# A change to a kernel

A Trainium2 kernel in raw Bass. Each change is traced through the code before it is run; then its result is given, and at the end why.

## The inputs

From the reference program:

~~~python
D_MODEL = 1024
BATCH = 1
SEQ = 256
DEPTH = 2
CTX_LEN = 256
GRID_W = 64
W_A = D_MODEL // 4
A_GROUPS = 4
A_CHUNK = 128
W_B = D_MODEL // 4
CONV_W = 3
HEAD_DIM = 64
W_C = D_MODEL // 2
N_HEADS = W_C // HEAD_DIM
N_KV = 2
WINDOW = 128
BLOCK = 128
MIX_WIDTH = W_A + W_B + W_C
ROPE_BASE = 10000.0
QUARTER = HEAD_DIM // 4
ATTN_SCALE = HEAD_DIM ** -0.5
EPS = 1e-6
SPLITS = (W_A, 2 * W_A, 2 * W_A + W_B, 2 * W_A + 2 * W_B, 2 * W_A + 3 * W_B,
          2 * W_A + 3 * W_B + W_C, 2 * W_A + 3 * W_B + W_C + N_KV * HEAD_DIM)
KV_START = 2 * W_A + 3 * W_B + W_C
IN_COLS = KV_START + 2 * N_KV * HEAD_DIM
N_EXPERTS = 16
N_GROUPS = 4
EXPERTS_PER_GROUP = N_EXPERTS // N_GROUPS
TOP_K = 2
D_EXPERT = 512
kernel_name = "hybrid_parallel_mixer_diffusion_trunk"
_drawn_inputs = setup_inputs
def setup_inputs(seed: int = 0) -> dict:
    key = jax.random.key(seed)
    ks = jax.random.split(key, 24)
    f32 = jnp.float32
    def nrm(k, shape, s):
        return jax.random.normal(k, shape, f32) * s
    return {
        "x": nrm(ks[0], (BATCH, SEQ, D_MODEL), 1.0),
        "c": nrm(ks[1], (BATCH, D_MODEL), 1.0),
        "ctx": nrm(ks[2], (BATCH, CTX_LEN, D_MODEL), 1.0),
        "c_ctx": nrm(ks[3], (D_MODEL,), 1.0),
        "w_mod": nrm(ks[4], (DEPTH, D_MODEL, 6 * D_MODEL), 0.5 * D_MODEL ** -0.5),
        "b_mod": nrm(ks[5], (DEPTH, 6 * D_MODEL), 0.02),
        "norm1_g": 1.0 + nrm(ks[6], (DEPTH, D_MODEL), 0.02),
        "norm2_g": 1.0 + nrm(ks[7], (DEPTH, D_MODEL), 0.02),
        "w_in": nrm(ks[8], (DEPTH, D_MODEL, IN_COLS), D_MODEL ** -0.5),
        "gmlp_g": 1.0 + nrm(ks[9], (DEPTH, W_A), 0.02),
        "w_s": nrm(ks[10], (DEPTH, A_GROUPS, A_CHUNK, A_CHUNK), A_CHUNK ** -0.5),
        "b_s": nrm(ks[11], (DEPTH, A_GROUPS, A_CHUNK), 0.02),
        "conv_w": nrm(ks[12], (DEPTH, CONV_W, W_B), CONV_W ** -0.5),
        "attn_sink": nrm(ks[13], (DEPTH, N_HEADS), 0.5),
        "w_out": nrm(ks[14], (DEPTH, MIX_WIDTH, D_MODEL), MIX_WIDTH ** -0.5),
        "router_w": nrm(ks[15], (D_MODEL, N_EXPERTS), D_MODEL ** -0.5),
        "router_b": nrm(ks[16], (N_EXPERTS,), 0.01),
        "w_gate": nrm(ks[17], (DEPTH, N_EXPERTS, D_MODEL, D_EXPERT), D_MODEL ** -0.5),
        "w_up": nrm(ks[18], (DEPTH, N_EXPERTS, D_MODEL, D_EXPERT), D_MODEL ** -0.5),
        "w_down": nrm(ks[19], (DEPTH, N_EXPERTS, D_EXPERT, D_MODEL), D_EXPERT ** -0.5),
        "final_g": 1.0 + nrm(ks[20], (D_MODEL,), 0.02),
    }
def setup_inputs(seed=0):
    import zlib
    import numpy as np
    out = dict(_drawn_inputs(seed))
    spreads = {}
    factors = {'gmlp_g': 6.049, 'b_s': 8.0, 'attn_sink': 21.756, 'final_g': 8.779}
    for name, (base, spread) in spreads.items():
        noise = np.random.default_rng([zlib.crc32(name.encode()), seed]).standard_normal(out[name].shape)
        drawn = base * np.exp(spread * noise) if base else spread * noise
        out[name] = __import__('jax').numpy.asarray(drawn.astype(out[name].dtype))
    for name, factor in factors.items():
        out[name] = (out[name] * factor).astype(out[name].dtype)
    return out
~~~

## The kernel

This version passes the check below. Parts that the changes do not touch are left out, as marked.

~~~python
from contextlib import ExitStack
import numpy as np
import concourse.bass as bass
from concourse import mybir
F32 = mybir.dt.float32
I32 = mybir.dt.int32
U32 = mybir.dt.uint32
ALU = mybir.AluOpType
ACT = mybir.ActivationFunctionType
AX = mybir.AxisListType.X
P = 128
MB = 1 << 20
# ... lines 13 to 15 left out
SLOTS = 32
# ... lines 17 to 43 left out
    before = (np.arange(n_experts)[None, :] < np.arange(n_experts + 1)[:, None]).reshape(1, -1)
    return np.concatenate([i < j, np.ones((P, P)), np.tile(before, (P, 1))], axis=1).astype(np.float32)
class Stage:
    def __init__(self, sem, total):
        self.sem, self.total = sem, total
    def at(self, layer, n):
        return layer * self.total + n
# ... lines 51 to 61 left out
        self.eng, self.sem, self.n = eng, sem, 0
# ... lines 63 to 66 left out
    def link(self, ins):
        self.eng.wait_ge(self.sem, self.inc(ins))
# ... lines 69 to 71 left out
def hybrid_trunk(nc, x, c, ctx, c_ctx, w_mod, b_mod, norm1_g, norm2_g, w_in, gmlp_g, w_s, b_s,
                 conv_w, attn_sink, w_out, router_w, router_b, w_gate, w_up, w_down, final_g,
                 consts, rconsts, out):
    DEPTH, D, _ = w_mod.shape
# ... lines 76 to 81 left out
    W_C = NH * HD
# ... lines 83 to 88 left out
    SCALE = HD ** -0.5
# ... lines 90 to 92 left out
    NX, NALL = 2, 4
    MODW = 6 * D
    NTILE = 2 * NALL * P // SLOTS + 2 * NE + 4
    AHEAD = P // SLOTS
    Q = D // AHEAD
# ... lines 98 to 104 left out
    NLAST = 3
    YZ = (2 * NE - NLAST) * SLOTS // P
# ... lines 107 to 109 left out
    with es:
        def sb(name, shape, dt=F32):
            return es.enter_context(nc.sbuf_tensor(name, shape, dt))
        def sem(name):
            return es.enter_context(nc.semaphore(name))
# ... lines 115 to 118 left out
        ysort = nc.dram_tensor("y_by_expert", [(NTILE + NLAST) * SLOTS, D], F32).ap()
        SLOT = 2 * KD * FE + KF * D
        big = sb("weight_ring", [P, RING * SLOT])
        xres = sb("residual", [P, NALL, D])
        ybuf = sb("conv_y", [P, D])
        vbuf = sb("gmlp_v", [P, D])
        qkbuf = sb("qk_tokens", [P, NALL * (W_C + 256) + NALL * P])
# ... lines 126 to 148 left out
        wtk = sb("gate_weights", [P, 2, NALL])
# ... lines 150 to 153 left out
        def gate_half(l, e, n, hf):
            if l + 1 == DEPTH and isinstance(e, int) and e == 2:
                apart = xres[:, NX:NALL, :].rearrange("p t n -> p (t n)") if hf == 0 else qtbuf[:, 2048:4096]
# ... lines 157 to 164 left out
        def up_rows(l, e, n, k0, k1):
            if l + 1 == DEPTH and isinstance(e, int) and e == 2 + RING and k1 <= HK:
                return xres[:, 0:NX, :].rearrange("p t n -> p (t n)").rearrange("p (k f) -> p k f", k=HK)[:, k0:k1, :]
# ... lines 168 to 182 left out
        def scale2(l, s):
            return work(l, 2048 * s, 1024) if NT[l] == NALL else qkbuf[:, 2048:3072]
# ... lines 185 to 188 left out
        def xt_high(l, t):
            a = 512 * t if NT[l] == NALL else 1024 + 512 * t
            return qkbuf[:, a:a + 512]
        def router_scaled(l, s):
            two = qkbuf[:, 2048:2304] if NT[l] == NALL else work(l, 12032, 256)
# ... lines 194 to 233 left out
            return big[:, 4096:6144] if pair == LATE else work(0, 10240, 2048)
        def ybuf2(t, k):
            if t < NX:
                return slot(1, 10240 + 1024 * t, 1024)
            if t == NALL - 1:
                return qtbuf[:, 3072:4096]
            a = 4096 + 1024 * (2 * t + k)
            return big[:, a:a + 1024]
        def ylow(t):
            return slot(1, KD * (W_C + KV2) + 1024 * t, 1024)
        rt0 = 8192
        def chosen_experts(l):
            return work(l, rt0 + 896, (NALL + 1) * NE)
        QW = W_C + 256
        qk = qkbuf[:, 0:NALL * QW].rearrange("p (t n) -> p t n", t=NALL)
        vv = qkbuf[:, NALL * QW:NALL * QW + NALL * P].rearrange("p (t n) -> p t n", t=NALL)
        vt = vbuf[:, :].rearrange("p (t n) -> p t n", t=NALL)
        yc = ybuf[:, :].rearrange("p (j t) -> p j t", j=2)
        rows = qtbuf[:, 0:P]
        ws_raw = qtbuf[:, P:P + 512].rearrange("p (h q) -> p h q", h=A_GROUPS)
        qT = qtbuf[:, 0:2048].rearrange("p (b t) -> p b t", b=4)
        kT = qtbuf[:, 2048:3072].rearrange("p (v t) -> p v t", v=NKV)
        inv_rows = qtbuf[:, 3072:3584].rearrange("p (h d) -> p h d", h=NH)
        inv_cols = qtbuf[:, 3584:4096]
        probt = [qkbuf[:, i * 1024:(i + 1) * 1024].rearrange("p (r k q) -> p r k q", r=2, k=4) for i in range(2)]
        h2 = qtbuf[:, :].rearrange("p (t n) -> p t n", t=NALL)
        hrow = [qkbuf[:, (4 + i) * Q:(5 + i) * Q] for i in range(2)]
# ... lines 261 to 267 stand in the diff
        place_diag = qkbuf[:, 0:512]
        gate_diag = qkbuf[:, 1024:1536]
        hits = qkbuf[:, 1024:1536].rearrange("p (k t) -> p k t", k=2)
        slots_equal = qkbuf[:, 1024:1792].rearrange("p (k t s) -> p k t s", k=2, t=NALL)
        onehot = qkbuf[:, 640:704].rearrange("p (t s) -> p t s", t=NX)
        equal = qkbuf[:, 704:832].rearrange("p (k t s) -> p k t s", k=2, t=NX)
        ones = qkbuf[:, 832:960]
        place_rows = qkbuf[:, 2304:2816].rearrange("p (k t) -> p k t", k=2)
        gate_rows = qkbuf[:, 2816:3328].rearrange("p (k t) -> p k t", k=2)
        spread = qkbuf[:, 3328:3584]
        late_equal = qkbuf[:, 2560:2560 + 4 * NLAST * SLOTS].rearrange("p (k t s) -> p k t s", k=2, t=NX)
        late_onehot = qkbuf[:, 0:2 * NLAST * SLOTS].rearrange("p (t s) -> p t s", t=NX)
        late_spread = [qkbuf[:, 2560 + 256 * i:2816 + 256 * i] for i in range(NLAST)]
        halves, late_from, late_by = (mrow[:, 448 + i:449 + i] for i in range(3))
        late_pos = mrow[:, 456:456 + 2 * NALL].rearrange("p (k t) -> p k t", k=2)
        late_moved = mrow[:, 464:464 + 2 * NX].rearrange("p (k t) -> p k t", k=2)
        late_rows = mrow[:, 472:472 + 2 * NX].bitcast(I32).rearrange("p (k t) -> p k t", k=2)
        g2q = ybuf[:, 0:Q]
        place = mt[:, 30:31]
        def late_turned(i):
            return pb[6 + i // 2][:, (i % 2) * 256:(i % 2) * 256 + 256]
        def late_tile(i):
            return slice((NTILE + i) * SLOTS, (NTILE + i + 1) * SLOTS)
        def final_x(t):
            return sums[:, :].rearrange("p (j t n) -> p t j n", j=AHEAD, t=NX)[:, t]
        def quarters_of(ap):
            return ap.rearrange("p (j n) -> p j n", j=AHEAD)
# ... lines 295 to 382 left out
        GATE, UP, DOWN = (0, 2), (1, 3), (4, 5)
        s_we = [[sem(f"s_expert_{r}_{i}") for i in range(6)] for r in range(RING)]
        def weights_at(l, r, use):
            return (l * len(range(r, NE, RING)) + use) * 16
        s_pick = Stage(sem('s_first_rows_chosen'), 2)
        s_first = Stage(sem('s_first_rows_picked'), 4)
        s_hrow = [sem(f's_hrow_{i}') for i in range(2)]
        s_hT = lsem('s_hT')
        s_gu = lsem('s_gateup')
        s_si = lsem('s_silu')
        s_a = lsem('s_a')
        s_aT = lsem('s_aT')
        s_d = lsem('s_down')
        s_y = lsem('s_y')
        s_yd = [sem(f's_ystored_{i}') for i in range(2)]
        s_oh = sem('s_tile_onehot')
        s_pk = sem('s_tile_rows_picked')
        s_diag = Stage(sem('s_last_onehot_then_diagonals'), 1)
        s_bc = Stage(sem('s_last_onehot_turned_then_token_rows'), 3)
        s_bcA = Stage(sem('s_last_spread_then_token_rows_copied'), 3)
        s_sp = sem('s_spread_matrix')
        s_sum = sem('s_tile_summed')
        s_begun = Stage(sem('s_last_tiles_summed_read_then_sums_begun'), 3)
        s_ch = sem('s_dve_tile_chain')
        s_g2q = sem('s_g2_quarters')
        s_g2 = Stage(sem("s_g2"), 32)
# ... lines 409 to 415 stand in the diff
        s_fin = sem('s_final')
        s_out = sem('s_out')
        s_r1, s_r2, s_vs, s_rv = (Stage(sem(n), 4) for n in ("s_root1", "s_root2", "s_vsum", "s_rootv"))
        s_rf = sem("s_root_final")
        s_yz = sem("s_ysort_rest")
        s_pl = sem("s_pool_chain")
        s_dv = sem("s_dve_chain")
        def proj_jobs(l):
            if l == 0:
                jobs = [("q", t, "A") for t in range(NT[l])] + [("kv", t, "V") for t in range(NALL)]
            else:
                jobs = [job for t in range(NALL) for job in ([("q", t, "A")] if t < NT[l] else []) + [("kv", t, "V")]]
            jobs += [("v", t, "A") for t in range(NT[l])]
            jobs += [("c", j, "A") for j in range(2)] + [("z", j, "V") for j in range(2)]
            jobs += [("u", j, "A") for j in range(2)] + [("b", j, "A") for j in range(2)]
            return jobs
        win_at = {"q": 0, "kv": W_C, "v": W_C + KV2, "c": W_C + KV2 + W_A, "z": W_C + KV2 + W_A + W_B,
                  "u": W_C + KV2 + W_A + 2 * W_B, "b": W_C + KV2 + 2 * W_A + 2 * W_B}
        def job_bank(l, n):
            return pb[n % 4 if n < len(proj_jobs(l)) - 2 else n - (len(proj_jobs(l)) - 2)]
        def bank_user(l, n):
            return n - 4 if n < len(proj_jobs(l)) - 2 else n - 2
        def turned_with(l, n):
            t = n - (len(proj_jobs(l)) - 7)
            return t if 0 <= t < NALL else None
        CHUNK_JOBS = {0: 4, 1: 5, 2: 6, 3: 7, 6: 8, 8: 9, 10: 10, 11: 11, 12: 12, 13: 13, 14: 14, 15: 15}
# ... lines 442 to 494 left out
        def _(sp):
# ... lines 496 to 570 left out
            sp.dma_start(xres[:, 0:NX, :], x.rearrange("a (t p) d -> p (a t) d", p=P)).then_inc(s_x[0], 16)
# ... lines 572 to 578 left out
            sp.dma_start(xres[:, NX:NALL, :], ctx.rearrange("a (t p) d -> p (a t) d", p=P)).then_inc(s_x[1], 16)
# ... lines 580 to 585 left out
            for l in range(DEPTH):
# ... lines 587 to 607 left out
                sp.dma_start(vbuf[:, :], norm2_g[l].partition_broadcast(P)).then_inc(s_a2.sem, 16)
# ... lines 609 to 644 left out
                if early:
                    sp.wait_ge(s_begun.sem, s_begun.at(l, 1))
# ... lines 647 to 649 left out
                if l + 1 < DEPTH:
                    for s in range(NT[l] // 2):
                        sp.dma_start(vbuf[:, :] if s == 0 else ybuf[:, :], mod_part(l, s, 5)).then_inc(s_g2.sem, 16)
                else:
                    for j in range(AHEAD):
                        sp.dma_start(g2q[j * SLOTS:(j + 1) * SLOTS, :],
                                     mod_d[l, 0, 5 * D + j * Q:5 * D + (j + 1) * Q].partition_broadcast(SLOTS)).then_inc(s_g2q, 16)
                    sp.dma_start(vbuf[:, :], final_g.partition_broadcast(P)).then_inc(s_fg, 16)
# ... lines 658 to 713 left out
        def _(pool):
# ... lines 715 to 728 left out
            for l in range(DEPTH):
# ... lines 730 to 745 left out
                if l == 0:
# ... lines 747 to 753 left out
                    for n in range(YZ, NZ):
                        pool.dma_start(ysort[n * P:(n + 1) * P, :], zeros).then_inc(s_yz, 16)
# ... lines 756 to 762 left out
                if l + 1 == DEPTH:
# ... lines 764 to 766 left out
                    nc.gpsimd.memset(ysb[0], 0.0).then_inc(s_y[l], 1)
# ... lines 768 to 778 left out
                pairs = pool.value_load(tab[l][0:1, NE + 1:NE + 2], min_val=NE - 2, max_val=NTILE // 2 - 4)
                with pool.Fori(0, pairs) as n:
                    for i in range(2):
                        pool.wait_ge(s_hT[l], n * 2 + (3 + i))
                        for q in range(AHEAD):
                            pool.dma_start(hrow[i][q * SLOTS:(q + 1) * SLOTS, :],
                                           hsort[bass.ds((n * 2 + (AHEAD + i)) * SLOTS, SLOTS), q * Q:(q + 1) * Q]).then_inc(s_hrow[i], 16)
                load_rows(pool, l + 1)
                load_small(pool, l + 1)
                def row_of(k, t):
                    return posi[:, k, t:t + 1] if t < NX else late_rows[:, k, t - NX:t - NX + 1]
                def stored(t):
                    return ysort[0:NTILE * SLOTS, :] if t < NX else ysort
                def gather_lower(t):
                    pool.indirect_dma_start(
                        out=ylow(t), out_offset=None, in_=stored(t),
                        in_offset=bass.IndirectOffsetOnAxis(ap=row_of(0, t).bitcast(U32), axis=0)).then_inc(s_ylow[t] if t < NX else s_ylowc, 16)
                def gather_upper(t):
                    pool.indirect_dma_start(
                        out=ybuf2(t, 1), out_offset=None, in_=stored(t),
                        in_offset=bass.IndirectOffsetOnAxis(ap=row_of(1, t).bitcast(U32), axis=0)).then_inc(s_yup[t], 16)
                last = (NE - 1 + l) % RING
                pool.wait_ge(s_we[last][3], weights_at(l, last, (NE - 1) // RING + 1))
                for i in range(2):
                    pool.wait_ge(s_yd[i], pairs * 64 + (64 if i == 0 else 0))
                pl.passed()
                for t in range(NX):
                    gather_lower(t)
                    gather_upper(t)
                pool.wait_ge(s_y[l], pairs * 2 + 5)
# ... lines 809 to 816 stand in the diff
                    gather_lower(t)
                    gather_upper(t)
                    if t == NX:
                        pool.wait_ge(s_ss.sem, s_ss.at(l + 1, 1))
                        inv_root(st[:, 1, 0:1], st[:, 0, 0:1], D).then_inc(s_r1.sem, 1)
            for t in range(NX):
                pool.wait_ge(s_ssf, t + 1)
                inv_root(st[:, 1, t:t + 1], st[:, 0, t:t + 1], D).then_inc(s_rf, 1)
        @block.scalar
        def _(act):
            def copy_mod(pair):
                act.wait_ge(s_modpe, pe_steps(pair))
                if pair >= 1:
                    act.wait_ge(s_modt, n_turned(pair))
                if n_stored(pair) > 0:
                    act.wait_ge(s_modw, 32 * n_stored(pair))
                nc.scalar.copy(mrow[:, :], mod_bank(pair)[:, :]).then_inc(s_mh, 1)
            def columns1(l, t):
                act.wait_ge(s_ta.sem, s_ta.at(l, 2 * t + 1))
                bank, s = h1_bank(l, t, 0), t // NX
                if l == 0 and t < NX:
                    ins = nc.scalar.copy(ht(l)[:, 0:HK, t * P:(t + 1) * P], bank[:, :].rearrange("p (k t) -> p k t", k=HK))
                else:
                    for k in range(HK):
                        ins = nc.scalar.activation(ht(l)[:, k, t * P:(t + 1) * P], bank[:, k * P:(k + 1) * P], ACT.Identity,
                                                   scale=a1t[:, s, k:k + 1], bias=sht[:, s, k:k + 1])
# ... lines 843 to 850 left out
            def scale_low(l, t):
                act.wait_ge(s_ylowc, 64)
                nc.scalar.activation(ylow(t), ylow(t), ACT.Copy, scale=wtk[:, 0, t:t + 1]).then_inc(s_yl.sem, 1)
# ... lines 854 to 856 left out
            for l in range(DEPTH):
                for t in range(NX if l == 0 else NALL):
# ... lines 859 to 864 left out
                    nc.scalar.activation(hr(l, t % 2), xres[:, t, :], ACT.Square, accum_out=st[:, 0, t:t + 1]).then_inc(s_ss.sem, 1)
# ... lines 866 to 874 left out
                if l == 0:
# ... lines 876 to 879 left out
                    for k in range(HK):
                        h = ht(l)[:, k, 0:NX * P]
                        nc.scalar.activation(h, h, ACT.Identity, scale=a1t[:, 0, k:k + 1], bias=sht[:, 0, k:k + 1]).then_inc(s_hmA, 1)
                    act.wait_ge(s_x[1], 16)
                    for t in range(NX, NALL):
                        act.wait_ge(s_ta.sem, s_ta.at(l, 2 * (t - 1)))
                        nc.scalar.activation(hr(l, t % 2), xres[:, t, :], ACT.Square, accum_out=st[:, 0, t:t + 1]).then_inc(s_ss.sem, 1)
# ... lines 887 to 907 left out
                def exps(i):
# ... lines 909 to 915 left out
                    for r in range(2):
                        h = 2 * b + r
                        nc.scalar.activation(prob(l, i % 2)[:, r, 0:n], score_pair(i)[:, r, 0:n], ACT.Exp, bias=nmx[:, u % 2, h:h + 1],
                                             scale=SCALE, accum_out=rsum[:, u % 2, h:h + 1]).then_inc(s_ex.sem, 1)
# ... lines 920 to 976 left out
                for n in range(1, 2 * NT[l]):
# ... lines 978 to 990 left out
                    if t >= 0:
                        act.wait_ge(s_ox.sem, s_ox.at(l, NT[l] + t + 1))
                        nc.scalar.activation(h2[:, t, :], xres[:, t, :], ACT.Square, accum_out=st[:, 2, t:t + 1]).then_inc(s_ss2.sem, 1)
# ... lines 994 to 996 left out
                def silu(T):
                    act.wait_ge(s_gu[l], T + 1)
                    nc.scalar.activation(sg, gate_bank(l)[0:2 * SLOTS, 0:Q], ACT.Silu).then_inc(s_si[l], 1)
# ... lines 1000 to 1003 left out
                    act.wait_ge(s_route.sem, s_route.at(l, TAB_AT[l]))
                    total = act.value_load(tab[l][0:1, NE:NE + 1], min_val=NE, max_val=NTILE - 8)
                    with act.Fori(0, total) as T:
                        silu(T)
                    continue
                act.sem_inc(s_y[l], 1)
                act.wait_ge(s_yz, 16 * (NZ - YZ))
                def store_rows(T, i, stored):
                    act.wait_ge(s_d[l], T + 1)
                    if stored is not None:
                        act.wait_ge(s_yd[i], stored * 64)
                    nc.scalar.copy(ysb[i], down_bank(l)[:, 0:Q]).then_inc(s_y[l], 1)
                    act.wait_ge(s_y[l], T + 2)
                    tile_rows = slice(T * SLOTS, (T + 1) * SLOTS) if isinstance(T, int) else bass.ds(T * SLOTS, SLOTS)
                    for q in range(AHEAD):
                        act.dma_start(ysort[tile_rows, q * Q:(q + 1) * Q], ysb[i][q * SLOTS:(q + 1) * SLOTS, :]).then_inc(s_yd[i], 16)
                silu(0)
                for T in range(1, AHEAD):
                    silu(T)
                    store_rows(T - 1, (T - 1) % 2, None if T < 3 else 1)
                act.wait_ge(s_tot.sem, s_tot.at(l, 1))
                pairs = act.value_load(tab[l][0:1, NE + 1:NE + 2], min_val=NE - 2, max_val=NTILE // 2 - 4)
                with act.Fori(0, pairs - 1) as n:
                    for i in range(2):
                        silu(n * 2 + (4 + i))
                        store_rows(n * 2 + (3 + i), 1 - i, n + (1 + i))
                for i in range(NLAST):
# ... lines 1031 to 1048 stand in the diff
                act.wait_ge(s_sum, total + 1)
                nc.scalar.activation(quarters_of(hr(l, t)), final_x(t), ACT.Square, accum_out=st[:, 0, t:t + 1]).then_inc(s_ssf, 1)
        @block.tensor
        def _(pe):
            pe.wait_ge(s_const, 16)
            pe.wait_ge(s_cvec, 32)
            pe.transpose(pb[0][:, 0:16], work(0, 9216, 128)[0:16, :], ident[0:16, 0:16]).then_inc(s_ctp, 1)
            def modulate(m):
                pair, c = m // 4, m % 4
                pe.wait_ge(s_wm[c], 16 * (pair + 1))
                if c == 0 and pair >= 2:
                    pe.wait_ge(s_mh, pair - 1)
                    pe.wait_ge(s_modtc, n_turned(pair - 1))
                for k in range(2):
                    if m == FIRST - 1 and k == 1:
                        pe.wait_ge(s_wm_half, 16)
                    for j in range(4):
                        mm = pe.matmul(mod_bank(pair)[32 * j:32 * j + 32, :], sct[:, 2 * c + k, :], wmodbuf(m)[:, k, j * MH:(j + 1) * MH],
                                       start=(c == 0 and k == 0), stop=(c == 3 and k == 1), tile_position=(0, 32 * j))
                mm.then_inc(s_modpe, 1)
            def sum_partials(pair):
                pe.wait_ge(s_acc, dve_chunk(4 * pair) + 4)
                pe.wait_ge(s_mh, pair - 1)
                pe.wait_ge(s_modtc, n_turned(pair - 1))
                one = cst[:, C_COUNT + 1:C_COUNT + 2]
                for j in range(4):
                    mm = pe.matmul(mod_bank(pair)[32 * j:32 * j + 1, :], one, partial(pair)[:, j * MH:(j + 1) * MH],
                                   start=True, stop=True, tile_position=(0, 32 * j))
# ... lines 1077 to 1082 left out
            for l in range(DEPTH):
# ... lines 1084 to 1136 left out
                def score(i):
# ... lines 1138 to 1143 left out
                    for r in range(2):
                        a = 64 * r
                        mm = pe.matmul(score_pair(i)[:, r, 0:n], qT[a:a + 64, b, t * P:(t + 1) * P], kT[a:a + 64, b // 2, k0:k0 + n],
                                       start=True, stop=True, tile_position=(a, 0))
                    mm.then_inc(s_sc.sem, 1)
                def gates():
# ... lines 1150 to 1152 left out
                    for j in range(2):
                        for t in range(NT[l]):
                            for r in range(2):
                                h = 2 * j + r
                                mm = pe.matmul(pb[6 + j][64 * r:64 * r + 64, t * P:(t + 1) * P], vt[:, t, h * 64:(h + 1) * 64], wst[:, h, :],
                                               start=True, stop=True, tile_position=(0, 64 * r))
# ... lines 1159 to 1175 left out
                            pe.wait_ge(s_pV.sem, s_pV.at(l, evacuated(J, user + 1, "V")))
# ... lines 1177 to 1223 left out
                def values(i):
# ... lines 1225 to 1229 left out
                        pe.wait_ge(s_ptV.sem, s_ptV.at(l, pt_done(l, i, "V")))
# ... lines 1231 to 1235 left out
                    for k in range(n // P):
                        for r in range(2):
                            mm = pe.matmul(pb[u % 2][64 * r:64 * r + 64, b * P:(b + 1) * P], vv[:, k0 // P + k, v0:v0 + HD], probt[i % 2][:, r, k, :],
                                           start=(k == 0), stop=(k == n // P - 1), tile_position=(0, 64 * r))
# ... lines 1240 to 1271 left out
                def turn_low(t):
# ... lines 1273 to 1275 left out
                    for k in range(HK):
                        mm = pe.transpose(pb[6 + t % 2][:, k * P:(k + 1) * P], xres[:, t, k * P:(k + 1) * P], ident)
                    mm.then_inc(s_xp.sem, 1)
                def turn_high(t):
# ... lines 1280 to 1284 left out
                    for k in range(HK):
                        mm = pe.transpose(pb[4 + t % 2][:, k * P:(k + 1) * P], xres[:, t, (HK + k) * P:(HK + k + 1) * P], ident)
# ... lines 1287 to 1296 left out
                def partial_logits(hf, t):
# ... lines 1298 to 1303 left out
                    for k in range(HK):
                        mm = pe.matmul(pb[0][32 * k:32 * k + NE, P:2 * P], router_scaled(l, t // NX)[:, hf * HK + k, :],
                                       (xt_low, xt_high)[hf](l, t)[:, k * P:(k + 1) * P], start=True, stop=True, tile_position=(0, 32 * k))
# ... lines 1307 to 1345 left out
                def start_sums(j):
                    mm = pe.matmul(pb[2 + j][:, :].rearrange("p (t n) -> p t n", t=NX), ident, xres[:, 0:NX, j * Q:(j + 1) * Q],
                                   start=True, stop=False)
                    if j == AHEAD - 1:
                        mm.then_inc(s_begun.sem, 1)
# ... lines 1351 to 1362 left out
                def gate_up(T, n, use, first):
# ... lines 1364 to 1366 left out
                    for k in range(KD):
# ... lines 1368 to 1370 left out
                        for g in range(4):
                            w, f = (gate_half(l, n - l, n, k // HK)[:, k % HK, :], up_rows(l, n - l, n, k, k + 1)[:, 0, :])[g // 2], (g % 2) * P
                            mm = pe.matmul(gate_bank(l)[32 * g:32 * g + 32, 0:Q].rearrange("p (c f) -> p c f", c=2), hTe[:, k * SLOTS:(k + 1) * SLOTS],
                                           w.rearrange("p (c f) -> p c f", c=2)[:, :, f:f + P], start=(k == 0), stop=(k == KD - 1), tile_position=(0, 32 * g))
                    mm.then_inc(s_gu[l], 1)
                def down(T, n, use, first):
                    pe.wait_ge(s_aT[l], T + 1)
                    pe.wait_ge(s_y[l], T + 1)
                    for k in range(KF):
                        if first and k % 2 == 0:
                            arrived(n, 4 + k // 2, use)
                        for g in range(4):
                            mm = pe.matmul(down_bank(l)[32 * g:32 * g + 32, 0:Q], aTe[:, k * SLOTS:(k + 1) * SLOTS],
                                           wdown(n)[:, k, g * Q:(g + 1) * Q], start=(k == 0), stop=(k == KF - 1), tile_position=(0, 32 * g))
                    mm.then_inc(s_d[l], 1)
                def spread_last_tiles():
                    pe.wait_ge(s_diag.sem, s_diag.at(l, 1))
                    for i in range(NLAST):
                        for t in range(NX):
                            for j in range(AHEAD):
                                mm = pe.matmul(late_turned(i)[32 * j:32 * j + 32, t * P:(t + 1) * P], late_onehot[:, t, i * SLOTS:(i + 1) * SLOTS], ident,
                                               start=True, stop=True, tile_position=(0, 32 * j))
                        mm.then_inc(s_bc.sem, 1)
                def add_late(t, tiles):
                    for i in tiles:
                        pe.wait_ge(s_bcA.sem, s_bcA.at(l, i + 1))
# ... lines 1397 to 1403 stand in the diff
                    with pe.Fori(lo + 1, hi) as T:
                        gate_up(T, n, use, False)
                        down(T - 1, n, use, True)
                def first_tile_index(e):
                    return pe.value_load(tab[l][0:1, e:e + 1], min_val=e, max_val=NTILE - 8)
                def pick(T):
                    pe.wait_ge(s_oh, T + 1)
                    for t in range(NX):
                        if isinstance(T, int) and t == NX - 1:
                            pe.wait_ge(s_h2.sem, s_h2.at(l, NT[l]))
                        for j in range(AHEAD):
                            mm = pe.matmul(pb[6][32 * j:32 * j + 32, 0:Q], onehot[:, t, :], h2[:, t, j * Q:(j + 1) * Q],
                                           start=(t == 0), stop=(t == NX - 1), tile_position=(0, 32 * j))
                    mm.then_inc(s_pk, 1)
                def add_to_sums(T, last):
                    pe.wait_ge(s_sp, T + 2)
                    pe.wait_ge(s_y[l], T + 2)
                    for t in range(NX):
                        for j in range(AHEAD):
                            mm = pe.matmul(pb[2 + j][:, t * Q:(t + 1) * Q], spread[32 * j:32 * j + 32, t * P:(t + 1) * P], ysb[0][32 * j:32 * j + 32, :],
                                           start=False, stop=last and t == NX - 1, tile_position=(32 * j, 0))
                    mm.then_inc(s_sum, 1)
                def token_rows(i, diag):
                    pe.wait_ge(s_diag.sem, s_diag.at(l, i + 1))
                    pe.matmul(pb[7 if i == 0 else 0][:, :], ones, diag, start=True, stop=True).then_inc(s_bc.sem, 1)
                if l + 1 == DEPTH:
# ... lines 1430 to 1453 left out
                def pick_first(T):
                    pe.wait_ge(s_pick.sem, s_pick.at(l, 1 if T == 0 else 2))
                    for t in range(NT[l]):
                        if T == 0 and t == NT[l] - 1:
                            pe.wait_ge(s_h2.sem, s_h2.at(l, NT[l]))
                        for j in range(AHEAD):
                            mm = pe.matmul(pick_bank(T)[32 * j:32 * j + 32, 0:Q], picked[:, t, T * SLOTS:(T + 1) * SLOTS], h2[:, t, j * Q:(j + 1) * Q],
                                           start=(t == 0), stop=(t == NT[l] - 1), tile_position=(0, 32 * j))
# ... lines 1462 to 1478 left out
                add_late(0, range(NLAST - 1))
# ... lines 1480 to 1482 left out
                add_late(0, range(NLAST - 1, NLAST))
                pe.wait_ge(s_begun.sem, s_begun.at(l, 2))
                add_late(1, range(NLAST))
        @block.vector
        def _(dve):
# ... lines 1488 to 1490 left out
            def rows1(l, t):
# ... lines 1492 to 1494 left out
                V.tensor_scalar(hr(l, t % 2), xres[:, t, :], st[:, 1, t:t + 1], None, ALU.mult).then_inc(s_hr.sem, 1)
# ... lines 1496 to 1512 left out
                ins.then_inc(s_acc, 1)
            def layer_columns(l):
                dve.wait_ge(s_rowsp.sem, s_rowsp.at(l, 1))
                link(V.tensor_copy(mt[:, 0:N_ROWS], small_bank(l, 0)[:, 0:N_ROWS]))
                both = lambda a: mt[:, a:a + KD].unsqueeze(1).broadcast_to([P, 2, KD])
                dve.wait_ge(s_modtc, n_turned(1 if l == 0 else NP))
                link(V.tensor_tensor(a1s[:, :, :], modt[:, l, 1, :, :], both(MT_BIAS + KD), ALU.add))
                link(V.tensor_tensor(sht[:, :, :], modt[:, l, 0, :, :], both(MT_BIAS), ALU.add))
                V.scalar_tensor_tensor(out=a1t[:, :, :], in0=a1s[:, :, :], scalar=1.0, in1=both(MT_N1),
                                       op0=ALU.add, op1=ALU.mult).then_inc(s_cols.sem, 1)
                dve.wait_ge(s_cols.sem, s_cols.at(l, 1))
            def w_s_and_sink(l):
                dve.wait_ge(s_rowsp.sem, s_rowsp.at(l, 2))
                V.tensor_copy(wst[:, :, :], small_bank(l, 1)[:, :].rearrange("p (h q) -> p h q", h=A_GROUPS)).then_inc(s_cols.sem, 1)
                V.tensor_scalar(nsink[:, :], sinkb[:, :], -1.0, None, ALU.mult).then_inc(s_cols.sem, 1)
            def columns1(l, t):
                dve.wait_ge(s_ta.sem, s_ta.at(l, 2 * t + 2))
                bank, s = h1_bank(l, t, 1), t // NX
                if l == 0 and t < NX:
                    ins = V.tensor_copy(ht(l)[:, HK:KD, t * P:(t + 1) * P], bank[:, :].rearrange("p (k t) -> p k t", k=HK))
                else:
                    for k in range(HK):
                        kk = HK + k
                        ins = V.tensor_scalar(ht(l)[:, kk, t * P:(t + 1) * P], bank[:, k * P:(k + 1) * P],
                                              a1t[:, s, kk:kk + 1], sht[:, s, kk:kk + 1], ALU.mult, ALU.add)
                ins.then_inc(s_tV.sem, 1)
            def combine(l, t):
# ... lines 1540 to 1562 stand in the diff
                lo, hi = ylow(1), ybuf2(1, 1)
                dve.wait_ge(s_begun.sem, s_begun.at(0, 3))
                dve.wait_ge(s_yup[1], 16)
                link(V.scalar_tensor_tensor(out=quarters_of(hi), in0=quarters_of(hi), scalar=wtk[:, 1, 1:2], in1=final_x(1), op0=ALU.mult, op1=ALU.add))
                dve.wait_ge(s_ylow[1], 16)
                link(V.scalar_tensor_tensor(out=hi, in0=lo, scalar=wtk[:, 0, 1:2], in1=hi, op0=ALU.mult, op1=ALU.add))
            def add_second_sums(l):
                hi = ybuf2(1, 1)
                link(V.tensor_tensor(hi, hi, vbuf[:, :], ALU.mult))
                columns1(l + 1, 0)
                V.tensor_tensor(xres[:, 1, :], xres[:, 1, :], hi, ALU.add).then_inc(s_comb.sem, 1)
                dve.wait_ge(s_comb.sem, s_comb.at(l, 2))
            for l in range(DEPTH):
                J = proj_jobs(l)
                N = NT[l] * P
                if l == 0:
                    rows1(l, 0)
                    rows1(l, 1)
                    columns1(l, 0)
                    columns1(l, 1)
                    layer_columns(l)
                    dve.wait_ge(s_tV.sem, s_tV.at(l, NX))
                    for kk in range(HK, KD):
                        h = ht(l)[:, kk, 0:NX * P]
                        V.tensor_scalar(h, h, a1t[:, 0, kk:kk + 1], sht[:, 0, kk:kk + 1], ALU.mult, ALU.add).then_inc(s_hmV, 1)
                    rows1(l, 2)
                    rows1(l, 3)
# ... lines 1590 to 1742 left out
                for s in range(NT[l] // 2):
                    sc2 = scale2(l, s)
                    link(V.scalar_tensor_tensor(out=sc2, in0=sc2, scalar=1.0, in1=vbuf[:, :], op0=ALU.add, op1=ALU.mult))
                def rows2_scaled(t):
                    dve.wait_ge(s_ss2.sem, s_ss2.at(l, t + 1))
                    link(V.tensor_tensor(h2[:, t, :], xres[:, t, :], scale2(l, t // NX), ALU.mult))
# ... lines 1749 to 1781 left out
                for hf in range(2):
                    for t in range(NT[l]):
# ... lines 1784 to 1791 left out
                        V.tensor_tensor(xres[:, t, half], xres[:, t, half], tmp, ALU.add).then_inc(s_ox.sem, 1)
# ... lines 1793 to 1809 left out
                pref = qkbuf[:, 0:(NE + 1) * NE]
# ... lines 1811 to 1932 left out
                link(V.tensor_reduce(wtk[:, 1, 0:T_], t3(posm), AX, ALU.add))
                V.tensor_reduce(wtk[:, 0, 0:T_], t3(gate), AX, ALU.add).then_inc(s_route.sem, 1)
                def first_rows(T):
                    dve.wait_ge(s_first.sem, s_first.at(l, T + 1))
                    V.transpose(hTe.rearrange("p (b s) -> p b s", b=KD), in_blocks(pick_bank(T)[:, 0:Q], KD)).then_inc(s_hT[l], 1)
# ... lines 1938 to 1940 left out
                def product(T):
# ... lines 1942 to 1946 left out
                    V.tensor_tensor(ae, sg, gate_bank(l)[2 * SLOTS:P, 0:Q], ALU.mult).then_inc(s_a[l], 1)
                    dve.wait_ge(s_a[l], T + 1)
                def last_tiles():
                    link(V.tensor_scalar(late_from, halves, -2.0 * SLOTS, float(NLAST * SLOTS), ALU.mult, ALU.add))
                    link(V.tensor_scalar(late_by, late_from, float(NTILE * SLOTS), None, ALU.add))
                    link(V.tensor_scalar(late_pos, posf[:, :, 0:NALL], late_from, None, ALU.add))
                    counts = cst[:, C_COUNT + 1:C_COUNT + 1 + NLAST * SLOTS]
                    shape = [P, 2, NX, NLAST * SLOTS]
# ... lines 1955 to 1958 left out
                    link(V.tensor_tensor(late_equal, late_equal, wtk[:, :, 0:NX].unsqueeze(3).broadcast_to(shape), ALU.mult))
# ... lines 1960 to 1968 left out
                def turn_picked(T):
                    dve.wait_ge(s_pk, T + 1)
                    V.transpose(hTe.rearrange("p (b s) -> p b s", b=KD), in_blocks(pb[6][:, 0:Q], KD)).then_inc(s_hT[l], 1)
# ... lines 1972 to 1979 left out
                if l + 1 == DEPTH:
                    dve.wait_ge(s_route.sem, s_route.at(l, WEIGHTS_AT[l]))
                    turn_picked(0)
                    V.tensor_tensor(gate_diag.rearrange("p (k t q) -> p k t q", k=2, t=NX), ident.unsqueeze(1).unsqueeze(1).broadcast_to([P, 2, NX, P]),
                                    wtk[:, :, 0:NX].unsqueeze(3).broadcast_to([P, 2, NX, P]), ALU.mult).then_inc(s_diag.sem, 1)
# ... lines 1985 to 1992 left out
                    with dve.Fori(0, total) as T:
# ... lines 1994 to 2005 left out
                        V.tensor_tensor(ysb[0], down_bank(l)[:, 0:Q], g2q, ALU.mult).then_inc(s_y[l], 1)
                    continue
                first_rows(0)
                for T in range(AHEAD - 1):
                    dve.wait_ge(s_gu[l], T + 1)
                    first_rows(T + 1)
                    product(T)
                    if T > 0:
                        dve.wait_ge(s_d[l], T)
                    turn_a()
                dve.wait_ge(s_tot.sem, s_tot.at(l, 1))
                pairs = dve.value_load(tab[l][0:1, NE + 1:NE + 2], min_val=NE - 2, max_val=NTILE // 2 - 4)
                last_tiles()
                with dve.Fori(0, pairs - 1) as n:
                    for i in range(2):
                        dve.wait_ge(s_gu[l], n * 2 + (4 + i))
                        turn_rows(i, n + 1)
                        product(n * 2 + (3 + i))
                        dve.wait_ge(s_d[l], n * 2 + (3 + i))
                        turn_a()
                for i in range(2):
                    dve.wait_ge(s_gu[l], pairs * 2 + (2 + i))
                    turn_rows(i, pairs)
                    product(pairs * 2 + (1 + i))
                    dve.wait_ge(s_d[l], pairs * 2 + (1 + i))
                    turn_a()
                dve.wait_ge(s_g2.sem, s_g2.at(l, 16 * (NT[l] // 2)))
                dve.wait_ge(s_gu[l], pairs * 2 + 4)
# ... lines 2034 to 2041 stand in the diff
                second_sums()
                rows1(l + 1, 0)
                add_second_sums(l)
                rows1(l + 1, 1)
                for t in range(NX, NT[l]):
                    combine(l, t)
                    rows1(l + 1, t)
                for t in range(2, NALL):
                    columns1(l + 1, t)
            l = DEPTH - 1
            dve.wait_ge(s_fg, 16)
            for t in range(NX):
                dve.wait_ge(s_ssf, NX)
                dve.wait_ge(s_rf, t + 1)
                V.scalar_tensor_tensor(out=quarters_of(hr(l, t)), in0=final_x(t), scalar=st[:, 1, t:t + 1], in1=quarters_of(vbuf[:, :]),
                                       op0=ALU.mult, op1=ALU.mult).then_inc(s_fin, 1)
_INS = ["x", "c", "ctx", "c_ctx", "w_mod", "b_mod", "norm1_g", "norm2_g", "w_in", "gmlp_g", "w_s", "b_s", "conv_w",
        "attn_sink", "w_out", "router_w", "router_b", "w_gate", "w_up", "w_down", "final_g"]
_OUTS = [((1, 256, 1024), "float32")]
def kernel(**inputs):
    import numpy as _np
    import concourse.bacc as _bacc
    from concourse import mybir as _mybir
    from concourse.bass_utils import run_bass_kernel_spmd as _run
    nc = _bacc.Bacc("TRN2", target_bir_lowering=False, num_devices=1)
    given = {name: _np.ascontiguousarray(inputs[name]) for name in _INS}
# ... lines 2068 to 2080 left out
~~~

## The check

Each version is built for the chip and then run in the instruction-level simulator with its race detector on. The run must end, and the outputs must be finite and agree with the reference within bounds. A version can fail by a data race, a semaphore race, a deadlock, NaN or inf, wrong values, a read of memory that it has not written, or a refusal by the build. The simulator fills memory that was never written with NaN and refuses most reads of bytes that still belong to an earlier tile.

## Change 1, to the kernel above

~~~diff
--- before.py
+++ after.py
@@ -261,7 +261,7 @@
         hTe = qkbuf[:, 6 * Q:7 * Q]
         sg = qkbuf[2 * SLOTS:P, 7 * Q:8 * Q]
         ae = qkbuf[0:2 * SLOTS, 7 * Q:8 * Q]
-        ysb = [qkbuf[:, (8 + i) * Q:(9 + i) * Q] for i in range(2)] + [qkbuf[:, 640:640 + Q]]
+        ysb = [qkbuf[:, (8 + i) * Q:(9 + i) * Q] for i in range(2)] + [qkbuf[:, 640:640 + Q], qkbuf[:, 192:192 + Q]]
         aTe = qkbuf[:, 2 * Q:2 * Q + P]
         picked = qkbuf[:, 0:2 * Q].rearrange("p (t s) -> p t s", t=NALL)
         zeros = qkbuf[:, 2560:3584]
@@ -409,7 +409,7 @@
         s_ylow = [sem(f"s_lower_rows_gathered_{t}") for t in range(NX)]
         s_ylowc = sem("s_last_rows_stored_then_lower_of_context")
         s_yup = [sem(f"s_upper_rows_gathered_{t}") for t in range(NALL)]
-        s_yl = Stage(sem("s_ylow_scaled"), 2)
+        s_yl = Stage(sem("s_ylow_scaled"), 3)
         s_comb = Stage(sem("s_combined"), 4)
         s_fg = sem('s_final_g')
         s_ssf = sem('s_ss_final')
@@ -809,8 +809,7 @@
                 pl.passed()
                 for q in range(2, AHEAD):
                     pool.dma_start(ysort[late_tile(NLAST - 1), q * Q:(q + 1) * Q], ysb[2][q * SLOTS:(q + 1) * SLOTS, :]).then_inc(s_ylowc, 16)
-                for i in range(2):
-                    pool.wait_ge(s_yd[i], pairs * 64 + (128 if i == 0 else 96))
+                pool.wait_ge(s_yd[1], pairs * 64 + 160)
                 pool.wait_ge(s_ylowc, 32)
                 pl.passed()
                 for t in range(NX, NT[l]):
@@ -1031,18 +1030,20 @@
                     act.wait_ge(s_bc.sem, s_bc.at(l, max(i + 1, 2)))
                     nc.scalar.copy(late_spread[i], late_turned(i)).then_inc(s_bcA.sem, 1)
                 def store_late(i):
-                    buf = (1, 0, 2)[i]
+                    buf = (1, 3, 2)[i]
                     act.wait_ge(s_d[l], pairs * 2 + (2 + i))
-                    if i < 2:
-                        act.wait_ge(s_yd[buf], pairs * 64 + 64 * i)
+                    if i == 0:
+                        act.wait_ge(s_yd[1], pairs * 64)
                     nc.scalar.copy(ysb[buf], down_bank(l)[:, 0:Q]).then_inc(s_y[l], 1)
                     act.wait_ge(s_y[l], pairs * 2 + (3 + i))
                     for q in range(AHEAD if i < 2 else 2):
-                        act.dma_start(ysort[late_tile(i), q * Q:(q + 1) * Q], ysb[buf][q * SLOTS:(q + 1) * SLOTS, :]).then_inc(s_yd[i % 2 ^ 1], 16)
+                        act.dma_start(ysort[late_tile(i), q * Q:(q + 1) * Q], ysb[buf][q * SLOTS:(q + 1) * SLOTS, :]).then_inc(s_yd[1], 16)
                 silu(pairs * 2 + 2)
                 store_late(0)
                 silu(pairs * 2 + 3)
                 store_late(1)
+                act.wait_ge(s_ylow[0], 16)
+                nc.scalar.activation(ylow(0), ylow(0), ACT.Copy, scale=wtk[:, 0, 0:1]).then_inc(s_yl.sem, 1)
                 store_late(2)
             l = DEPTH - 1
             for t in range(NX):
@@ -1397,7 +1398,7 @@
                         pe.wait_ge(s_y[l], hi + 1 if i == NLAST - 1 else hi)
                         for j in range(AHEAD):
                             mm = pe.matmul(pb[2 + j][:, t * Q:(t + 1) * Q], late_spread[i][32 * j:32 * j + 32, t * P:(t + 1) * P],
-                                           ysb[(1, 0, 2)[i]][32 * j:32 * j + 32, :], start=(i == 0), stop=(i == NLAST - 1), tile_position=(32 * j, 0))
+                                           ysb[(1, 3, 2)[i]][32 * j:32 * j + 32, :], start=(i == 0), stop=(i == NLAST - 1), tile_position=(32 * j, 0))
                     if i == NLAST - 1:
                         mm.then_inc(s_begun.sem, 1)
                 def later_tiles(lo, hi, n, use):
@@ -1540,23 +1541,23 @@
                 lo, hi = ylow(t), ybuf2(t, 1)
                 g2 = ybuf[:, :]
                 dve.wait_ge(s_yup[t], 16)
-                dve.wait_ge(s_yl.sem, s_yl.at(l, t - NX + 1))
+                dve.wait_ge(s_yl.sem, s_yl.at(l, t - NX + 2))
                 link(V.scalar_tensor_tensor(out=lo, in0=hi, scalar=wtk[:, 1, t:t + 1], in1=lo, op0=ALU.mult, op1=ALU.add))
                 if l + 1 < DEPTH and t % 2 == 1:
                     columns1(l + 1, t // 2)
                 link(V.tensor_tensor(lo, lo, g2, ALU.mult))
                 V.tensor_tensor(xres[:, t, :], xres[:, t, :], lo, ALU.add).then_inc(s_comb.sem, 1)
                 dve.wait_ge(s_comb.sem, s_comb.at(l, t + 1))
-            def add_gathered(k):
-                y = (ylow(0), ybuf2(0, 1))[k]
-                dve.wait_ge((s_ylow, s_yup)[k][0], 16)
-                link(V.scalar_tensor_tensor(out=y, in0=y, scalar=wtk[:, k, 0:1], in1=vbuf[:, :], op0=ALU.mult, op1=ALU.mult))
-                link(V.tensor_tensor(xres[:, 0, :], xres[:, 0, :], y, ALU.add))
+            def first_gathered(l):
+                dve.wait_ge(s_yl.sem, s_yl.at(l, 1))
+                dve.wait_ge(s_yup[0], 16)
+                link(V.scalar_tensor_tensor(out=ylow(0), in0=ybuf2(0, 1), scalar=wtk[:, 1, 0:1], in1=ylow(0), op0=ALU.mult, op1=ALU.add))
             def add_first_sums(l):
-                y = ybuf2(0, 1)
+                y = ylow(0)
                 dve.wait_ge(s_begun.sem, s_begun.at(0, 1))
-                V.tensor_tensor(quarters_of(y), final_x(0), quarters_of(vbuf[:, :]), ALU.mult).then_inc(s_begun.sem, 1)
+                V.tensor_tensor(quarters_of(y), final_x(0), quarters_of(y), ALU.add).then_inc(s_begun.sem, 1)
                 dve.wait_ge(s_begun.sem, s_begun.at(0, 2))
+                link(V.tensor_tensor(y, y, vbuf[:, :], ALU.mult))
                 V.tensor_tensor(xres[:, 0, :], xres[:, 0, :], y, ALU.add).then_inc(s_comb.sem, 1)
                 dve.wait_ge(s_comb.sem, s_comb.at(l, 1))
             def second_sums():
@@ -2034,8 +2035,7 @@
                 product(pairs * 2 + 3)
                 dve.wait_ge(s_d[l], pairs * 2 + 3)
                 turn_a()
-                add_gathered(0)
-                add_gathered(1)
+                first_gathered(l)
                 layer_columns(l + 1)
                 add_first_sums(l)
                 w_s_and_sink(l + 1)
~~~

### Trace

1. The hunks in order.
 - `ysb` gains a fourth buffer, `qkbuf[:, 192:448]`.
 - `s_yl` becomes a Stage of 3.
 - Pool's last `s_yd` wait becomes a single one, `s_yd[1]` at `pairs*64+160`.
 - `store_late` uses buffers 1, 3, 2, keeps a buffer wait only for i=0, and sends all its increments to `s_yd[1]`.
 - ACT scales `ylow(0)` between `store_late(1)` and `store_late(2)`.
 - PE's `add_late` reads `ysb[(1, 3, 2)[i]]`.
 - `combine` waits one higher on `s_yl`.
 - `add_gathered` becomes `first_gathered`, and `add_first_sums` works in `ylow(0)`.
 - The DVE call site follows.

2. Bytes of `ysb[3]`. Q=256. `late_onehot` is `qkbuf[:, 0:192]`, `aTe` is 512:640, `ysb[2]` is 640:896, and `hrow` starts at 1024. Columns 192:448 therefore touch none of these. They do lie inside `picked` (0:512). Could `picked` still be read? ACT's copy follows `act.wait_ge(s_d[l], pairs * 2 + (2 + i))`, which is 2·pairs+3 for i=1. PE issues `pick_first` before those downs, and the Trainium skill's TensorE page says matmuls start and complete in program order. The reads are over, and the DVE writes of `picked` precede them through `s_pick`. Parts of `last_tiles` are left out; its named targets are `late_equal` (2560:2944) and `late_onehot`, both outside.

3. Write, then read, of `ysb[3]`. ACT copies with `.then_inc(s_y[l], 1)`. The first `sem_inc` plus tiles 0..2·pairs give 2·pairs+2; `store_late(0)` makes it 2·pairs+3 and `store_late(1)` 2·pairs+4. ACT waits for `pairs*2+(3+i)` = 2·pairs+4 before its DMAs. PE's `add_late` waits for `hi` when i<2. The setting of `hi` is left out, but the last tile's `down`, T=2·pairs+3, itself waits for `s_y >= T+1` = 2·pairs+4. `hi` is likely the same value, the number of tiles. The same four-quarter layout is used, with all 128 partitions written.

4. Who overwrites 192:448 next, while the store DMAs may still be reading? In layer 1, `qk[:, 0, 0:512]` is `qkbuf[:, 0:512]`, evacuated by ACT for job ("q", 0). ACT's layer-1 loop, `for t in range(NX if l == 0 else NALL)`, first squares all four tiles. Tile 2 needs `combine(2)`, which waits `s_yup[2]`. That gather comes after Pool's `wait_ge(s_yd[1], pairs * 64 + 160)`, so all the stores have landed by then. The wait before the Square is in left-out lines, but the Square reads the new `xres`.
 The definition of `hr` is also left out. Could `hr(1, 0)`, 1024 wide, cover 192:448? If contiguous in `qkbuf`, it would have to cover 640:896 too (the columns below 640 cannot hold 1024). That is `ysb[2]`, which `add_late(1, ...)` still reads after `s_begun` 2 in the old kernel. No overlap can be shown.

5. Counts on `s_yd`. Buffer 0 stores tiles 0, 2, ..., 2·pairs: pairs+1 stores of 4·16, so `pairs*64+64`. Buffer 1 stores 1, 3, ..., 2·pairs−1: `pairs*64`. For pairs=14 these are 960 and 896. Late stores add 64+64+32=160 to `s_yd[1]`, making 1056 = `pairs*64+160`, the full total, so no partial increments can satisfy it early. Pool's earlier wait on `s_yd[0]` at `pairs*64+64` is already the final value, so removing the later one loses no ordering. Pool's earlier wait on `s_yd[1]` at `pairs*64` cannot be met by late increments: ACT waits for that same value before it copies and issues `store_late(0)`. The `i == 0` wait guards reuse of `ysb[1]`; buffers 3 and 2 are used once here. There is no semaphore race.

6. DRAM. Gathers for t<NX read `ysort[0:NTILE*SLOTS]`; late stores write from row NTILE·SLOTS up. Context gathers read all of `ysort`, after 160 on `s_yd[1]` and 32 on `s_ylowc`. The ranges are either disjoint or ordered.

7. Does the new `act.wait_ge(s_ylow[0], 16)` deadlock? It stands ahead of `store_late(2)`. Pool reaches `gather_lower(0)` after its `hrow` loop, whose last wait is `s_hT` 2·pairs+2; then `load_rows`, `load_small`, `s_we[last][3]`, and the two `s_yd` waits. The last expert's weights must have arrived for `s_gu` 2·pairs+4, which `silu(pairs*2+3)` has already awaited. The `s_yd` values come from stores already issued. Pool's wait for `s_y` 2·pairs+5, which does need `store_late(2)`, follows the gathers for tiles 0 and 1. The bodies of `load_rows` and `load_small` are left out; nothing printed ties them to the third late store. DVE's last `product` and `turn_a` need `silu(2·pairs+3)` and `s_d` 2·pairs+3, both independent of the new wait. No cycle appears.

8. The ACT scale. Its operands are SBUF with a `[P,1]` scale, the form `scale_low` already uses. `wtk` was written by DVE before `last_tiles`, which reads it in `late_equal`. DVE then releases `s_diag`, PE `s_bc`, and ACT waits on `s_bc`: ordered. The gather into `ylow(0)` is covered by the full 16.

9. `s_yl`: ACT increments to 1 for tile 0, then 2 and 3 from `scale_low`. DVE waits 1 in `first_gathered`, then for t=2 `2-2+2`=2, and for t=3, 3. All increments come from ACT in program order. Only layer 0 reaches these.

10. `first_gathered` computes w1·upper + w0·lower into `ylow(0)`, after `s_yl` 1 and `s_yup[0]`, with `link` before the next use. Both tensor inputs start at partition 0. `add_first_sums` adds `final_x(0)`: a single PSUM input, which the skill's PSUM page allows. It waits for `s_begun` 1, increments to 2, waits 2, multiplies by `vbuf` under `link`, then adds to `xres` with `s_comb`. `vbuf` holds stream 0's gate, loaded behind the `s_g2` wait of 32. The result is xres + g2·(w0·lower + w1·upper + sums), equal to the old sum of three products apart from rounding.

11. `ylow(0)` now lives until `s_comb` 1. Could the next weight load overwrite it early? `slot(1, 6144+)` takes a load in left-out lines. `ylow(0)` and `ylow(1)` fill 6144:8192, the size of the 2048-column v block. `ylow(1)` is last read later on DVE, in `second_sums`; a load covering both must already be held past that. The visible `if early` wait on `s_begun` fits the last layer's reuse of `xres` after `start_sums`, but its lines are left out. This stays the least visible point.

12. `s_begun` keeps its PE, DVE, PE sequence, so PE's `add_late(1)` still starts after DVE has read bank halves for tile 0. No new PSUM overlap arises.

13. Weighing: no fault follows from the printed lines. The riskiest new access is the store DMA out of `ysb[3]` against layer 1's reuse of columns 0:512; Pool's `pairs * 64 + 160` wait, reaching ACT through the context gathers and combines, closes it. The version is expected to pass.

Verdict before the run: it passes the check (chance of passing: 86 in 100).

### Result

The version passed the check.

## Why change 1 passed

A near version failed with a semaphore race:

~~~text
SemaphoreRace: Activation (I-1635) increments semaphore 222:s_ystored_0 from 1216 to 1232 and is not ordered after Pool (I-1099)'s wait for it >= 1216, which can be met by Activation (I-1584) (incremented it to 1168), Activation (I-1589) (incremented it to 1184), Activation (I-1594) (incremented it to 1200), Activation (I-1599) (incremented it to 1216) and also by Activation (I-1589) (incremented it to 1184), Activation (I-1594) (incremented it to 1200), Activation (I-1599) (incremented it to 1216) and this update: on hardware the wait may pass after either.
~~~

From that version to this one:

~~~diff
--- before.py
+++ after.py
@@ -810,6 +810,5 @@
                 for q in range(2, AHEAD):
                     pool.dma_start(ysort[late_tile(NLAST - 1), q * Q:(q + 1) * Q], ysb[2][q * SLOTS:(q + 1) * SLOTS, :]).then_inc(s_ylowc, 16)
-                for i in range(2):
-                    pool.wait_ge(s_yd[i], pairs * 64 + (128 if i == 0 else 96))
+                pool.wait_ge(s_yd[1], pairs * 64 + 160)
                 pool.wait_ge(s_ylowc, 32)
                 pl.passed()
@@ -1039,5 +1038,5 @@
                     act.wait_ge(s_y[l], pairs * 2 + (3 + i))
                     for q in range(AHEAD if i < 2 else 2):
-                        act.dma_start(ysort[late_tile(i), q * Q:(q + 1) * Q], ysb[buf][q * SLOTS:(q + 1) * SLOTS, :]).then_inc(s_yd[i % 2 ^ 1], 16)
+                        act.dma_start(ysort[late_tile(i), q * Q:(q + 1) * Q], ysb[buf][q * SLOTS:(q + 1) * SLOTS, :]).then_inc(s_yd[1], 16)
                 silu(pairs * 2 + 2)
                 store_late(0)
~~~

The weakest place is Pool's earlier wait for the ordinary stores, `pool.wait_ge(s_yd[i], pairs * 64 + (64 if i == 0 else 0))`. The old kernel reused `ysb[0]` for late tile 1, so ACT first waited for `s_yd[0]` at `pairs*64+64`, and the late increments could not help Pool's wait. With `ysb[3]` that ACT wait goes.

In the near version late tile 1 still incremented `s_yd[i % 2 ^ 1]`, which is `s_yd[0]` for i=1. The message's 1216 equals `pairs*64+64` with pairs = 18. It cannot be the near version's later wait at `pairs*64+128`, which is the total of that semaphore, because I-1635 goes past 1216. So I-1099 is the earlier Pool wait, and I-1635 is a store of late tile 1, the only late tile on `s_yd[0]`. Three ordinary increments plus I-1635 could stand for the missing fourth, I-1584, so the wait could pass before one quarter had landed.

Here every late store that ACT issues uses `.then_inc(s_yd[1], 16)`; Pool's two quarters of late tile 2 use `s_ylowc`. Nothing increments `s_yd[0]` past 1216 in this layer. On `s_yd[1]`, `act.wait_ge(s_yd[1], pairs * 64)` holds all late stores until 1152 is reached, the same value Pool awaits. The final wait, 1152 + 160 = 1312, is the full total.

The deciding rule is in the message: a wait must not be satisfiable by alternative sets of increments. The Trainium skill's DMA page gives the hardware reason: DMAs sharing a semaphore can fill each other's count.

The trace in hindsight. The forecast was right. Step 2's list of the targets of `last_tiles` omits `late_from`, `late_by` and `late_pos`, which lie in `mrow` and so change nothing. Step 3's value of `hi` cannot be checked, since its setting is left out. Step 5 decided it: it counts 960 and 896 for 14 pairs, finds the late stores' total of 160 all on `s_yd[1]`, and closes Pool's earlier wait with ACT's wait for the same value. It noticed that `s_yd[0]` is already final at the earlier wait, but did not say that leaving late tile 1 on it, with Pool's earlier wait unchanged, would be a semaphore race once ACT's wait was dropped; the near run shows that. The pass settles, for the simulator, the doubts in steps 3, 4, 7 and 11, which rested on left-out lines: the setting of `hi`, the definition of `hr` and the wait before the Square, the bodies of `load_rows` and `load_small`, and the weight load over `ylow(0)`. Chip behaviour was not run.

To carry over. When a store moves to a fresh buffer and its reuse wait is dropped, check whether that wait also kept the store's completion increments from meeting another engine's wait on the same semaphore. If it did, the increments must still be ordered after that wait or after the increments it counts, or that wait must take the full total with them included, or they must go to another semaphore for which this holds, such as one whose earlier count is still awaited before the store is issued.
